# Layer with convolution, memory and block attention branches and gated MLP

A Trainium2 kernel in Tile, and a series of changes to it. Each change is traced through the code, then its result is given.

Weights stream from HBM in pieces and are cut into a high and a low float32r half, so that `mm3` forms each product from three matmuls on TensorE; gates, norms and branches use Scalar and Vector. In the up-projection the program walks a list of numbered steps: the jobs stored for a step run first, then that step's matmuls, then its `after` call. A generator given to `later` resumes one step later for each `yield`. `manual_schedule` names PE, Vector, Scalar, SP and Pool there, so each engine issues in written order, while Tile adds the waits for data and for slots. Plain pairs take eight steps each; fast pairs replace eight half-size block products by seven, using sums of the normed input that `sum_rows` builds in `tmp` tiles (eight slots) and `sum_split` cuts.

## The inputs

The reference program's inputs, by name, type and shape:

~~~text
x: float32 [1, 512, 1024]
mem: float32 [1, 256, 1024]
g_mix: float32 [1024]
w_in: float32 [1024, 6656]
b_gate: float32 [3072]
conv_w: float32 [3, 512]
conv_b: float32 [512]
moba_q_gain: float32 [64]
moba_k_gain: float32 [64]
g_mem: float32 [1024]
w_mem_kv: float32 [1024, 1024]
memq_gain: float32 [128]
memk_gain: float32 [128]
w_br_conv: float32 [512, 1024]
w_br_moba: float32 [512, 1024]
w_br_mem: float32 [512, 1024]
w_o: float32 [1024, 1024]
g_ffn: float32 [1024]
w_up: float32 [1024, 5632]
ffn_conv_w: float32 [3, 2816]
ffn_conv_b: float32 [2816]
w_down: float32 [2816, 1024]
~~~

## The kernel

This version passes the check below. Parts that the changes do not touch are left out, as marked.

~~~python
from contextlib import ExitStack
import concourse.bass as bass
import concourse.bass_isa as bass_isa
import concourse.tile as tile
from concourse import mybir
from concourse._compat import with_exitstack
F32 = mybir.dt.float32
FR = mybir.dt.float32r
AF = mybir.ActivationFunctionType
ALU = mybir.AluOpType
RED = bass_isa.ReduceOp
AX = mybir.AxisListType
P = 128
S = 512
D = 1024
KD = D // P
ML = 256
NF = 22
EPS = 1e-6
NEG = -3.0e38
LOOK = 2
AHEAD = 5
NWARM = 16
FAST = frozenset(range(6, 21))
LEAD = 7
SPILL = (14, 15, 16, 17)
PLAN = """
x0 c0 c1 x1 c2 x2 q0 q1 x0 c0 c1 Q0 x1 c2 Q1 c3 x3 x4 q2 c4 x2 q1 c3 Q2 q3 x5 x6 c5 q4 x7 x3 Q3
x4 q2 c4 Q4 q3 x5 Q5 q5 q6 q7 x6 c5 Q6 q4 x7 q5 q6 q7 m0 m1 m2 m3 c6 m4 m5 m6 m7 R0 R0 m0 R0 R0
m1 R0 c7 m2 m3 c6 R0 R0 R0 R0 R0 m4 m5 m6 m7 c7 n0 n1 n2 n3 Q7 Q7 c8 c8 n4 n5 n6 n7 s0 s1 K0 K1
c9 c9 s2 s3 N0 c10 h0 N0 c10 N0 h0 N0 h0 N0 K2 c11 h1 c11 N0 h1 h1 K3 c12 h2 c12 N0 h2 N0 h2 N0
K0 K1 V0 V1 c13 h3 c13 h3 h3 V2 V3 K2 K3 c14 h4 c14 h4 h4 V4 V5 c15 h5 c15 h5 h5 V6 V7 N0 c16 h6
c16 h6 h6 C0 h7 h7 h7
"""
VEC = {}
_c = 0
for _n, _w in (
    ("g_mix", 8), ("g_mem", 8), ("g_ffn", 8), ("b_gate", 24),
    ("conv_w", 12), ("conv_b", 4),
    ("q_gain", 1), ("k_gain", 1), ("mq_gain", 1), ("mk_gain", 1),
    ("f_w", 66), ("f_b", 22),
):
    VEC[_n] = (_c, _w)
    _c += _w
NVEC = _c
T_B, T_C, T_X, T_Q, T_K, T_V, T_QM, T_G = 0, 4, 8, 12, 16, 20, 24, 28
def weight_units():
    u = []
    def inner(m, c, nk):
        u.extend((m, k, c) for k in range(nk))
    def outer(m, cs, nk):
        u.extend((m, k, c) for k in range(nk) for c in cs)
    outer("w_in", range(T_QM, T_QM + 4), KD)
    for c in range(4):
        inner("w_mem_kv", c, KD)
    outer("w_mem_kv", range(4, 8), KD)
    for c in range(4):
        for t in (T_C, T_X, T_B):
            inner("w_in", t + c, KD)
    for p in range(4):
        if p == 3:
            outer("w_in", range(T_V, T_V + 4), KD)
        inner("w_in", T_Q + p, KD)
        inner("w_in", T_K + p, KD)
    for g, m, ahead in ((0, "w_br_conv", 0), (2, "w_br_mem", 0), (1, "w_br_moba", AHEAD)):
        n = max(ahead, 1)
        for j in range(n):
            inner("w_in", T_G + 8 * g + j, KD)
        for j in range(8):
            inner(m, j, 4)
            if n + j < 8:
                inner("w_in", T_G + 8 * g + n + j, KD)
    outer("w_o", range(4), KD)
    for c in range(4, 8):
        inner("w_o", c, KD)
    outer("w_up", (0, NF, 1, NF + 1), KD)
    for f in range(2, NF):
        if f in FAST:
            for ks in (range(4), range(4, KD)):
                for c in (f, NF + f):
                    u.extend(("w_up", k, c) for k in ks)
        else:
            inner("w_up", f, KD)
            inner("w_up", NF + f, KD)
    outer("w_down", range(4), NF)
    for c in range(4, 8):
        inner("w_down", c, NF)
    return u
def piece_sizes(n):
    s = [2, 2, 4]
    while sum(s) < n:
        s.append(min(8, n - sum(s)))
    return s
@with_exitstack
def layer_kernel(ctx: ExitStack, tc: tile.TileContext, xT, memT, vecs, ws, outT):
    nc = tc.nc
    units = weight_units()
    sizes = piece_sizes(len(units))
    cp = ctx.enter_context(tc.tile_pool(name="cp", bufs=1))
    wp = ctx.enter_context(tc.tile_pool(name="wp", bufs=3))
    tp = ctx.enter_context(tc.tile_pool(name="tp", bufs=8))
    ps = ctx.enter_context(tc.tile_pool(name="ps", bufs=1, space=bass.MemoryType.PSUM))
    hp = ctx.enter_context(tc.tile_pool(name="hp", bufs=16))
    mp = ctx.enter_context(tc.tile_pool(name="mp", bufs=8))
    ctx.enter_context(tc.manual_schedule(engines={mybir.EngineType.PE}))
    mid = ctx.enter_context(ExitStack())
    cm = mid.enter_context(tc.tile_pool(name="cm", bufs=1))
    count = [0]
    def nm(s):
        count[0] += 1
        return f"{s}_{count[0]}"
    tmps = [0]
    def tmp(n=S, dt=F32):
        i = tmps[0]
        if i is not None:
            tmps[0] = (i + 1) % 10
            if i >= 8:
                return cm.tile([P, n], dt, tag="tmp", name=nm("tmp"), bufs=2)
        return tp.tile([P, n], dt, tag="tmp", name=nm("tmp"), bufs=8)
    PSB = {"acc": 4, "s": 2, "m": 2}
    def bank(tag="acc"):
        return ps.tile([P, 512], F32, tag=tag, name=nm(tag), bufs=PSB[tag])
    warm = cm.tile([P, ML], FR, name="warm")
    nc.vector.memset(warm.bitcast(F32), 0.0)
    vec = cp.tile([P, NVEC], F32, name="vec")
    nc.scalar.dma_start(vec, vecs)
    def V(name, i=0):
        c = VEC[name][0] + i
        return vec[:, c : c + 1]
    nc.scalar.preload_act_table_set("natural_log_exp_and_others")
    eps = cp.tile([P, 1], F32, name="eps")
    nc.vector.memset(eps, EPS)
    half_b = cp.tile([P, 24], F32, name="half_b")
    tasks = []
    clock = [0]
    def spawn(gen, delay=0):
        tasks.append([clock[0] + delay, gen])
    def advance():
        clock[0] += 1
        for t in list(tasks):
            if t[0] <= clock[0]:
                try:
                    t[0] = clock[0] + next(t[1])
                except StopIteration:
                    tasks.remove(t)
    st = {"u": 0, "left": 0, "off": 0, "loaded": 0, "dram": 0, "cut": 0, "use": 0, "n": 0, "look": 0}
    raws, cuts = {}, {}
    def load_piece():
# ... lines 149 to 152 left out
        raw = wp.tile([P, 8 * P], F32, tag="raw", name=nm("raw"), bufs=3)
# ... lines 154 to 160 left out
    def cut_steps():
# ... lines 162 to 168 left out
        hi = wp.tile([P, 8 * P], FR, tag="hi", name=nm("hi"), bufs=3)
        lo = wp.tile([P, 8 * P], FR, tag="lo", name=nm("lo"), bufs=3)
# ... lines 171 to 175 left out
    def cut_piece():
        for _ in cut_steps():
            pass
    def take(want, n=1):
        for i in range(n):
            assert units[st["u"] + i] == want[i], (units[st["u"] + i], want[i])
        if st["left"] == 0:
            i = st["use"]
            st["use"] = i + 1
            while st["cut"] <= min(i + st["look"], len(sizes) - 1):
                cut_piece()
            while st["loaded"] < min(st["cut"] + 2, len(sizes)):
                load_piece()
            cuts.pop(i - 1, None)
# ... lines 190 to 197 left out
    def passed(n):
        st["n"] += n
        while st["n"] >= 4:
            st["n"] -= 4
            advance()
    def mm3(out, l, r, start, stop):
        nc.tensor.matmul(out, l[0], r[0], start=start, stop=False)
        nc.tensor.matmul(out, l[1], r[0], start=False, stop=False)
        nc.tensor.matmul(out, l[0], r[1], start=False, stop=stop)
    def split_steps(dst, src, scale=None):
        hi, lo = dst
        if scale is None:
            nc.scalar.activation(hi, src, AF.Copy)
            yield
            nc.vector.tensor_sub(lo, src, hi.bitcast(F32))
        else:
            nc.scalar.activation(hi, src, AF.Copy, scale=scale)
            yield
            nc.vector.scalar_tensor_tensor(
                lo, src, scale, hi.bitcast(F32), op0=ALU.mult, op1=ALU.subtract
            )
    def split(dst, src, scale=None):
        for _ in split_steps(dst, src, scale):
            pass
    def proj_inner(mat, col, rhs, tag="acc"):
        out = bank(tag)
        nk = len(rhs)
        for k in range(nk):
            mm3(out, take([(mat, k, col)]), rhs[k], k == 0, k == nk - 1)
            if k < nk - 1:
                passed(1)
        return out
    def proj_outer(mat, cols, rhs, tags):
        outs = [bank(t) for t in tags]
        nk = len(rhs)
        for k in range(nk):
            for o, c in zip(outs, cols):
                mm3(o, take([(mat, k, c)]), rhs[k], k == 0, k == nk - 1)
            if k < nk - 1:
                passed(len(cols))
        return outs
    def small(n):
        return tp.tile([P, n], F32, tag=f"ty{n}", name=nm("ty"), bufs=6)
    def fold(dst, src, op):
        nc.vector.tensor_reduce(
            dst, src.rearrange("p (b i) -> p b i", i=32), axis=AX.X, op=op, apply_transpose=True
        )
    def spread(dst, src):
        n = src.shape[-1]
        nc.vector.transpose(
            dst.rearrange("p (b i) -> p b i", i=32),
            src.unsqueeze(2).to_broadcast([src.shape[0], n, 32]),
        )
    def join_steps(part, op, width=P, act=True):
        def shift(n):
            swap = small(part.shape[-1])
            for a in range(0, P, n):
                dst, src = swap[a : a + n, :], part[a ^ n : (a ^ n) + n, :]
                if act:
                    nc.scalar.activation(dst, src, AF.Copy)
                else:
                    nc.vector.tensor_copy(dst, src)
            return swap
# ... lines 261 to 268 left out
    def join(part, op, width=P):
        for _ in join_steps(part, op, width):
            pass
    def root_steps(w, v):
        s = small(v.shape[-1])
        nc.scalar.activation(s, v, AF.Ln, bias=eps)
        nc.scalar.activation(s, s, AF.Exp, scale=-0.5)
        yield
        nc.vector.scalar_tensor_tensor(w, v, EPS, s, op0=ALU.add, op1=ALU.mult)
        yield
        nc.vector.scalar_tensor_tensor(w, w, -0.5, s, op0=ALU.mult, op1=ALU.mult)
        yield
        nc.vector.scalar_tensor_tensor(w, w, 1.5, s, op0=ALU.add, op1=ALU.mult)
    def inv_root(v):
        w = small(v.shape[-1])
        for _ in root_steps(w, v):
            pass
        return w
    def row_steps(out, w, mean):
        part = small(mean.shape[-1] // 32)
        fold(part, mean, ALU.add)
        yield
        yield from join_steps(part, ALU.add, act=False)
        yield
        yield from root_steps(w, part)
        yield
        spread(out, w)
    def head_norm(q, gain, wait):
        n = q.shape[-1]
        sq = tmp()[:, :n]
        nc.scalar.activation(sq, q, AF.Square, scale=P ** -0.5)
        part = small(n // 32)
        fold(part, sq, ALU.add)
        join(part, ALU.add)
        r = inv_root(part)
        yield wait
        rows = tmp()[:, :n]
        spread(rows, r)
        nc.vector.scalar_tensor_tensor(q, q, gain, rows, op0=ALU.mult, op1=ALU.mult)
    yp = mid.enter_context(tc.tile_pool(name="yp", bufs=8))
    att = mid.enter_context(ExitStack())
    vp = att.enter_context(tc.tile_pool(name="vp", bufs=8))
    sp = att.enter_context(tc.tile_pool(name="sp", bufs=2))
# ... lines 312 to 320 left out
    def load_x(k):
        xr.append(mp.tile([P, S], F32, tag="mj", name=nm("xr")))
        nc.sync.dma_start(xr[k], xT[:, k, :])
    def load_mem(k):
        mr = vp.tile([P, 2, ML], F32, tag="v", name=nm("mr"))
        nc.sync.dma_start(mr, memT[:, k : k + 2, :])
        mraw.extend([mr[:, 0, :], mr[:, 1, :]])
    for step in "xwwxwxxwxxwxxmwmmm":
        if step == "x":
            load_x(len(xr))
        elif step == "w":
            load_piece()
        else:
            load_mem(len(mraw))
    ss_x = vp.tile([P, S], F32, tag="v", name="ss_x")
    rb = cm.tile([P, S], F32, name="rb")
    spots = [("st", 9)] * 8 + [("ph", 4)] * 3 + [("pl", 4)] * 3 + [("S", 2)] * 2
    spots = iter(spots)
    def spot():
        tag, n = next(spots)
        return sp.tile([P, 1280 if tag == "S" else S], FR, tag=tag, name=nm("xs"), bufs=n)[:, :S]
# ... lines 342 to 344 left out
    ss_m = sp.tile([P, ML], F32, tag="mb", name="ss_m", bufs=2)
    rmb = sp.tile([P, ML], F32, tag="mb", name="rmb", bufs=2)
    rmw = cp.tile([P, 8], F32, name="rmw")
    rmcol = cp.tile([P, 2], F32, name="rmcol")
    qacc = [bank("acc") for _ in range(4)]
    mh, hx, qm_n, kk, km, vm = ([] for _ in range(6))
    def x_split(k):
        xs.append((spot(), spot()))
        yield from split_steps(xs[k], xr[k], V("g_mix", k))
    def m_split(k):
        t = yp.tile([P, 2 * ML], FR, tag="yb", name=nm("mh"), bufs=8)
        mh.append((t[:, :ML], t[:, ML:]))
        yield from split_steps(mh[k], mraw[k], V("g_mem", k))
    def x_square(k):
        t = tmp() if k else ss_x
        nc.scalar.activation(t, xr[k], AF.Square, scale=D ** -0.5)
        yield
        if k:
            nc.vector.tensor_add(ss_x, ss_x, t)
    def m_square(k):
        t = tmp()[:, :ML] if k else ss_m
        nc.scalar.activation(t, mraw[k], AF.Square, scale=D ** -0.5)
        if k:
            nc.gpsimd.tensor_add(ss_m, ss_m, t)
        yield
    def q_scale(i):
        q = yp.tile([P, S], F32, tag="yr", name=nm("qmn"), bufs=7)
        nc.vector.tensor_mul(q, qacc[i], rb)
        qm_n.append(q)
        yield
    def h_steps(k):
        hl = tuple(hp.tile([P, S], FR, tag="h", name=nm("h")) for _ in range(2))
        nc.vector.scalar_tensor_tensor(
            xr[k], xr[k], V("g_mix", k), rb, op0=ALU.mult, op1=ALU.mult
        )
        yield
        hx.append(hl)
        yield from split_steps(hl, xr[k])
    def qm(k):
        for c in range(4):
            if k == KD - 1 and c == 2:
                yield
            mm3(qacc[c], take([("w_in", k, T_QM + c)]), xs[k], k == 0, k == KD - 1)
        yield
    def mem_k(c):
        acc = bank("s" if c < 2 else "acc")
        for k in range(KD):
            mm3(acc[:, :ML], take([("w_mem_kv", k, c)]), mh[k], k == 0, k == KD - 1)
        kk.append(tmp()[:, :ML])
        yield
        nc.scalar.activation(kk[c], acc[:, :ML], AF.Copy)
    vacc = []
    def mem_v(k):
        if k == 0:
            vacc.extend(bank("acc") for _ in range(2))
        w = take([("w_mem_kv", k, 4 + c) for c in range(4)], 4)
        for t in range(2):
            l = tuple(a[:, t * P : (t + 1) * P] for a in mh[k])
            mm3(vacc[t], l, w, k == 0, k == KD - 1)
        yield
    first = []
    def conv_c(i):
        first.append(proj_inner("w_in", T_C, xs))
        yield
    begin = {
        "x": x_split, "m": m_split, "q": x_square, "n": m_square, "h": h_steps,
        "c": lambda i: cut_steps(), "Q": qm, "K": mem_k, "V": mem_v, "C": conv_c, "s": q_scale,
        "R": lambda i: row_steps(rb, small(16), ss_x), "N": lambda i: row_steps(rmb, rmw, ss_m),
    }
    steps = {}
# ... lines 415 to 423 left out
    def mem_values():
        for a in range(4):
            r = slice(32 * a, 32 * a + 32)
            nc.scalar.activation(rmcol[r, :], rmw[r, a:8:4], AF.Copy)
        for t in range(2):
            hl = tuple(vp.tile([P, S], FR, tag="v", name=nm("vm")) for _ in range(2))
            split(hl, vacc[t], rmcol[:, t : t + 1])
            vm.append(hl)
        yield 1
    spawn(mem_values(), 1)
    def mem_key(i):
        t = vp.tile([P, 2 * ML], FR, tag="v", name=nm("km"))
        hl = (t[:, :ML], t[:, ML : 2 * ML])
        km.append(hl)
        nc.vector.tensor_mul(kk[i], kk[i], rmb)
        yield from head_norm(kk[i], V("mk_gain"), 2)
        split(hl, kk[i])
# ... lines 441 to 443 left out
    def mem_head(i):
        qh = (
            sp.tile([P, S], FR, tag="st", name=nm("qmh"), bufs=9),
            sp.tile([P, S], FR, tag="st", name=nm("qml"), bufs=9),
# ... lines 448 to 451 left out
        sb = sp.tile([P, 1280], F32, tag="S", name=nm("S"), bufs=2)
# ... lines 453 to 459 left out
        mb = sp.tile([P, S], F32, tag="mb", name=nm("mb"), bufs=2)
        nc.gpsimd.partition_all_reduce(mb, mx, P, RED.max)
        pr = []
        for t in range(2):
# ... lines 464 to 466 left out
            hl = tuple(
                sp.tile([P, S], FR, tag=g, name=nm(g), bufs=4) for g in ("ph", "pl")
# ... lines 469 to 481 left out
        y = yp.tile([P, S], F32, tag="yr", name=nm("ymem"), bufs=7)
# ... lines 483 to 488 left out
    def conv3(u, w, b):
        t = tmp()
        nc.scalar.activation(t, u[:, 0:S], AF.Identity, bias=b, scale=w[0])
        nc.vector.scalar_tensor_tensor(t, u[:, 1 : S + 1], w[1], t, op0=ALU.mult, op1=ALU.add)
        nc.vector.scalar_tensor_tensor(t, u[:, 2 : S + 2], w[2], t, op0=ALU.mult, op1=ALU.add)
        return t
    y_conv = []
    for c in range(4):
        src = xs if c == 0 else hx
        cc = tmp()
        if c == 0:
            nc.vector.tensor_mul(cc, first[0], rb)
            nc.vector.tensor_mul(cc, cc, rb)
        else:
            nc.scalar.activation(cc, proj_inner("w_in", T_C + c, src), AF.Copy)
        passed(1)
        acc = proj_inner("w_in", T_X + c, src)
        u = tp.tile([P, S + 2], F32, tag="u", name=nm("u"), bufs=2)
# ... lines 507 to 514 left out
        hl = tuple(yp.tile([P, S], FR, tag="yb", name=nm("yc"), bufs=8) for _ in range(2))
# ... lines 516 to 519 left out
    def halves(j):
        return slice(64 * j, 64 * j + 64), slice(64 - 64 * j, 128 - 64 * j)
    def pair(p):
        part = small(32)
        for i, first in enumerate((T_Q, T_K)):
            t = mp.tile([P, S], F32, tag="mj", name=nm("qkn"))
# ... lines 526 to 540 left out
    def values():
# ... lines 542 to 549 left out
        for t in range(4):
            tiles = []
            for i in range(2):
                w = vp.tile([P, S], FR, tag="v", name=nm("v"))
# ... lines 554 to 561 left out
    OFF = (0, 512, 896, 1152)
    pairs, qs = {}, {}
    def moba_head(h):
# ... lines 565 to 567 left out
        if j == 0:
            qs[p] = tuple(
                sp.tile([P, S], FR, tag="st", name=nm(n), bufs=9)
# ... lines 571 to 579 left out
        k2 = sp.tile([P, S], FR, tag="st", name=nm("k2"), bufs=9)
# ... lines 581 to 583 left out
        sb = sp.tile([P, 1280], F32, tag="S", name=nm("S"), bufs=2)
        for t in range(4):
            q0 = min(P * t, 256)
            n = S - q0
            acc = bank("s")
# ... lines 589 to 606 left out
        mb = sp.tile([P, S], F32, tag="mb", name=nm("mb"), bufs=2)
        nc.gpsimd.partition_all_reduce(mb, mx, P, RED.max)
        acc = None
        for t in range(4):
            w = S - P * t
            q0 = min(P * t, 256)
            n = S - q0
            a = sb[:, OFF[t] : OFF[t] + w]
            nc.vector.tensor_sub(a, a, mb[:, P * t :])
            nc.scalar.activation(a, a, AF.Exp, scale=0.125)
        for t in range(4):
            w = S - P * t
            q0 = min(P * t, 256)
            n = S - q0
            a = sb[:, OFF[t] : OFF[t] + w]
            hl = tuple(
                sp.tile([P, S], FR, tag=g, name=nm(g), bufs=4) for g in ("ph", "pl")
# ... lines 624 to 636 left out
            if t in (1, 3):
                yield 6 if t == 1 else 1
            else:
                last = hl
                continue
            if acc is None:
                acc = bank("m")
            for i, x in ((t - 1, last), (t, hl)):
                c0 = 256 * (p % 2) + P * j
                l = vt[i][p // 2][:, c0 : c0 + P]
                i0 = min(P * i, 256)
                for b in x:
                    nc.tensor.matmul(
                        acc[:, i0:], l, b[:, : S - i0],
                        start=i == 0 and b is x[0], stop=i == 3 and b is x[1],
                    )
        if j == 0:
            y = yp.tile([P, S], F32, tag="yr", name=nm("ym"), bufs=7)
# ... lines 655 to 669 left out
    def gate(g, j, z):
        acc = proj_inner("w_in", T_G + 8 * g + j, hx)
        i = 8 * g + j
        nc.scalar.activation(z, acc, AF.Tanh, bias=half_b[:, i : i + 1], scale=0.5)
        passed(1)
    def branch(g, mat, y, last=None, zs=()):
        zs = list(zs)
        for j in range(8):
# ... lines 678 to 681 left out
            acc = proj_inner(mat, j, y)
            if merged[j] is None:
                merged[j] = mp.tile([P, S], F32, tag="mj", name=nm("mj"))
                nc.vector.scalar_tensor_tensor(
                    merged[j], z, 1.0, acc, op0=ALU.add, op1=ALU.mult
                )
            else:
                nc.vector.scalar_tensor_tensor(z, z, 1.0, acc, op0=ALU.add, op1=ALU.mult)
                nc.vector.tensor_add(merged[j], merged[j], z)
            if last is not None:
                last(j)
            passed(1)
            if len(zs) < 8:
                zs.append(tmp())
                gate(g, len(zs) - 1, zs[-1])
    def split_y(src):
        out = []
        for a in src:
            hl = tuple(yp.tile([P, S], FR, tag="yb", name=nm("yb"), bufs=8) for _ in range(2))
            split(hl, a)
            out.append(hl)
        return out
    branch(0, "w_br_conv", y_conv)
    branch(2, "w_br_mem", split_y(y_mem))
    zs = []
    for j in range(AHEAD):
        zs.append(yp.tile([P, S], F32, tag="yr", name=nm("z"), bufs=7) if j < 3 else tmp())
        gate(1, j, zs[j])
    while tasks:
        advance()
    y_moba = split_y([pairs[p][0] for p in range(4)])
    att.close()
    op = mid.enter_context(tc.tile_pool(name="op", bufs=16))
    xres = op.tile([P, KD, S], F32, tag="xres", name="xres", bufs=1)
    nc.sync.dma_start(xres, xT)
    mg = []
    def merged_done(j):
        hl = tuple(op.tile([P, S], FR, tag="mg", name=nm("mg")) for _ in range(2))
        split(hl, merged[j], 0.5)
        mg.append(hl)
    branch(1, "w_br_moba", y_moba, merged_done, zs)
    x2, h2 = [], []
    ss_2 = yp.tile([P, S], F32, tag="yr", name="ss_2", bufs=7)
    dp = ctx.enter_context(tc.tile_pool(name="dp", bufs=1, space=bass.MemoryType.DRAM))
    x2d = dp.tile([KD, P, S], F32, name="x2d")
    md = {f: dp.tile([P, S], F32, name=f"md{f}") for f in SPILL}
    def residual(acc, k):
        x = mp.tile([P, S], F32, tag="mj", name=nm("x2"))
        nc.vector.tensor_add(x, acc, xres[:, k, :])
        hl = tuple(hp.tile([P, S], FR, tag="h", name=nm("h2")) for _ in range(2))
        split(hl, x, V("g_ffn", k))
        nc.sync.dma_start(x2d[k], x)
        x2.append(x)
        h2.append(hl)
        if k == 0:
            nc.scalar.activation(ss_2, x, AF.Square, scale=D ** -0.5)
        else:
            sq = tmp()
            nc.scalar.activation(sq, x, AF.Square, scale=D ** -0.5)
            nc.vector.tensor_add(ss_2, ss_2, sq)
    for k, acc in enumerate(proj_outer("w_o", range(4), mg, ["acc"] * 4)):
        residual(acc, k)
    for c in range(4, 8):
        residual(proj_inner("w_o", c, mg, tag="s"), c)
    mid.close()
    tmps[0] = None
    H = S // 2
    KH = KD // 2
    fm = ctx.enter_context(tc.tile_pool(name="fm", bufs=NF - 8 - len(SPILL), reuse_waits="tile"))
    fast = ExitStack()
    fs = fast.enter_context(tc.tile_pool(name="fs", bufs=1, reuse_waits="tile"))
    r2b = fs.tile([P, 2 * S], F32, tag="sx", name="r2b", bufs=3)[:, :S]
    mf = {}
    def taps(f):
        return [V("f_w", NF * i + f) for i in range(3)], V("f_b", f)
    up = ExitStack()
    up.enter_context(
        tc.manual_schedule(
            engines={
                mybir.EngineType.DVE, mybir.EngineType.Activation, mybir.EngineType.SP,
                mybir.EngineType.Pool,
            }
        )
    )
    steps = []
    jobs = {}
    now = [-1]
    def at(i, job):
        jobs.setdefault(max(i, now[0] + 1), []).append(job)
    def later(gen, wait=1):
        def go():
            if next(gen, "end") is None:
                at(now[0] + 1, go)
        if wait:
            at(now[0] + wait, go)
        else:
            go()
    assert st["left"] == 0 and st["cut"] == st["use"] + 2 and st["loaded"] == st["cut"] + 2
    base = st["cut"]
    done = {-1}
    PLACES = 6
    ends = [-1, -1, -1, -1, 3, 7]
    wanted = []
    cutn = [0]
    n_up = 2 * (NF - 2) + 2
    def load_next():
        while st["loaded"] - base < n_up:
            i = st["loaded"]
            m = i - base
            if m % 2 == 0:
                pool, before, bufs = fs, m - 4 if m > 4 else -1, 2
            else:
                pool, before, bufs = wp, {3: -1, 5: -1, 7: 0, 9: 1}.get(m, m - 8), 1
                if m % 8 == 3:
                    pool = fs
            if before not in done:
                break
            if pool is fs:
                tag = ("ra", "rb")[m % 2]
                raw = fs.tile([P, 8 * P], F32, tag=tag, name=nm(tag), bufs=bufs)
                d0 = st["dram"]
                nc.sync.dma_start(raw, ws[d0 : d0 + 8 * P * P].rearrange("(p c) -> p c", p=P))
                st["dram"] = d0 + 8 * P * P
                raws[i] = raw
                st["loaded"] = i + 1
            else:
                load_piece()
    def raw_done(i):
        done.add(i)
        load_next()
    def place(n):
        i = cutn[0]
        cutn[0] = i + 1
        pool = fs if i % PLACES in (1, 2, 3) else wp
        return tuple(
            pool.tile([P, 8 * P], FR, tag=t, name=nm(t), bufs=3)[:, :n] for t in ("hi", "lo")
        )
    def cut_at(first, last, src, raw=None, by_dma=False, lead=LEAD, known=None):
        out = []
        def high():
            a = src()
            n = a.shape[-1]
            out.extend(place(n))
            nc.scalar.activation(out[0], a, AF.Copy)
            if not by_dma:
                return
            nc.scalar.activation(out[1], a, AF.Copy, scale=-1.0)
            for c in range(0, n, 4 * P):
                c = slice(c, c + 4 * P)
                nc.gpsimd.dma_start(out[1][:, c], a[:, c], accum_op=ALU.add)
            if raw is not None:
                raw_done(raw)
        def low():
            nc.vector.tensor_sub(out[1], src(), out[0].bitcast(F32))
            if raw is not None:
                raw_done(raw)
        def put(h):
            if known:
                known(h)
            at(h, high)
            if not by_dma:
                at(h + 1, low)
        wanted.append((first - lead, last, put))
        return out
    def cut_raw(i, first, last, by_dma=False, lead=LEAD):
        return cut_at(first, last, lambda: raws[base + i], i, by_dma, lead)
    def put_cuts():
        h = 0
        for early, last, put in sorted(wanted, key=lambda w: w[0]):
            h = max(h, early, ends[-PLACES] + 1)
            ends.append(last)
            put(h)
    def blocks(hl, k, n=1):
        return tuple(a[:, k * P : (k + n) * P] for a in hl)
    accs = []
    def outer_step(w, k, i):
        def go():
            if not accs:
                accs.extend(bank("acc") for _ in range(4))
            for j in (i, i + 1):
                mm3(accs[j], blocks(w, 4 * (k % 2) + j), h2[k], k == 0, k == KD - 1)
        return go
    at(0, lambda: nc.scalar.preload_act_table_set("natural_log_exp_and_others"))
    for i in range(4):
        w = list(cuts.pop(base - 2 + i)) if i < 2 else cut_raw(i - 2, 4 * i, 4 * i + 3, lead=8)
        for k in (2 * i, 2 * i + 1):
            for j in (0, 2):
                steps.append((outer_step(w, k, j), None))
    chain = row_steps(r2b, small(16), ss_2)
    def factors(n):
        for _ in range(n):
            next(chain, None)
    at(0, lambda: factors(6))
    at(1, lambda: factors(9))
    hn = [None] * KD
    def norm(k):
        nc.vector.scalar_tensor_tensor(
            x2[k], x2[k], V("g_ffn", k), r2b, op0=ALU.mult, op1=ALU.mult
        )
    def norm_split(k):
        hn[k] = tuple(hp.tile([P, S], FR, tag="h", name=nm("hn")) for _ in range(2))
        split(hn[k], x2[k])
    for k in range(KD):
        at(2 + k // 2, lambda k=k: norm(k))
        at(max(6 + k // 2, 2 * k + 2), lambda k=k: norm_split(k))
    def taps_of(f, u, b):
        ws, bias = taps(f)
        t = tmp()
        nc.scalar.activation(t, u[:, 0:S], AF.Identity, bias=bias, scale=ws[0])
        yield
        for i in (1, 2):
            nc.vector.scalar_tensor_tensor(
                t, u[:, i : S + i], ws[i], t, op0=ALU.mult, op1=ALU.add
            )
        yield
        nc.scalar.activation(t, t, AF.Silu)
        yield
        gate_up(f, b, t)
    def gate_up(f, b, t):
        if f in SPILL:
            nc.vector.tensor_mul(t, b, t)
            nc.sync.dma_start(md[f], t)
            mf[f] = None
            return
        n = sum(m is not None for m in mf.values())
        pool, tag = (fm, "mf") if n < NF - 8 - len(SPILL) else (mp, "mj")
        m = pool.tile([P, S], F32, tag=tag, name=nm("mf"))
        nc.vector.tensor_mul(m, b, t)
        mf[f] = m
    us = [tp.tile([P, S + 2], F32, tag="u", name=nm("u"), bufs=2) for _ in range(2)]
    for u in us:
        nc.gpsimd.memset(u[:, 0:2], 0.0)
    def padded():
        us.append(us.pop(0))
        return us[-1]
    def first_pairs():
        for f in range(2):
            u, b = padded(), tmp()
            nc.vector.tensor_mul(u[:, 2 : S + 2], accs[2 * f], r2b)
            nc.vector.tensor_mul(b, accs[2 * f + 1], r2b)
            later(taps_of(f, u, b), 0)
    at(16, first_pairs)
    sums = [[] for _ in range(4)]
    raw_sums = {}
    def sum_rows(k):
        if k % 2 == 0:
            raw_sums[k] = [tmp() for _ in range(4)]
        top, low, c = x2[k], x2[k + KH], slice(H * (k % 2), H * (k % 2) + H)
        t1, t2, t3, t4 = (r[:, c] for r in raw_sums[k & ~1])
        nc.vector.tensor_sub(t1, top[:, H:], top[:, :H])
        nc.vector.tensor_sub(t2, low[:, H:], t1)
        yield
        nc.vector.tensor_sub(t3, low[:, H:], top[:, H:])
        nc.vector.tensor_sub(t4, low[:, :H], t2)
    def sum_split(k, n):
        hl = tuple(fs.tile([P, S], FR, tag="t", name=nm("t"), bufs=16) for _ in range(2))
        split(hl, raw_sums[k][n])
        sums[n].extend(tuple(a[:, H * i : H * i + H] for a in hl) for i in range(2))
    for k in range(KH):
        later_at = 24 + 8 * (k // 2) + 2 * (k % 2)
        at(later_at, lambda k=k: later(sum_rows(k), 0))
    for k in range(0, KH, 2):
        for n in range(4):
            at(28 + 4 * k + n, lambda k=k, n=n: sum_split(k, n))
    def rows(k0, c0):
        return [tuple(a[:, c0 : c0 + H] for a in hn[k]) for k in range(k0, k0 + KH)]
    def plain_pair(f):
        tags = ("acc", "acc") if f % 2 else ("s", "m")
        ws, bias = taps(f)
        box = {}
        def mms(w, h, j):
            def go():
                if j == 0:
                    box[h] = bank(tags[h])
                for k in (2 * j, 2 * j + 1):
                    mm3(box[h], blocks(w, k), hn[k], k == 0, k == KD - 1)
            return go
        def conv():
            acc, t = box[0], tmp()
            box["t"] = t
            nc.scalar.activation(t, acc, AF.Identity, bias=bias, scale=ws[2])
            yield
            for i in (1, 2):
                nc.vector.scalar_tensor_tensor(
                    t[:, i:], acc[:, : S - i], ws[2 - i], t[:, i:], op0=ALU.mult, op1=ALU.add
                )
            yield
            nc.scalar.activation(t, t, AF.Silu)
        for h in range(2):
            s = len(steps)
            by_dma = f < min(FAST) and (h == 1 or f < 4)
            w = cut_raw(2 * (f - 2) + 2 + h, s, s + 3, by_dma, LEAD + 4 if by_dma else LEAD)
            after = (lambda: later(conv(), 0), lambda: gate_up(f, box[1], box["t"]))[h]
            for j in range(4):
                steps.append((mms(w, h, j), after if j == 3 else None))
    def product(out, w, o, r, first):
        for k in range(KH):
            l = blocks(w, o + k)
            for x, (a, b) in enumerate(((l[0], r[k][0]), (l[1], r[k][0]), (l[0], r[k][1]))):
                nc.tensor.matmul(
                    out[:, :H], a, b, start=first and k == 0 and x == 0,
                    stop=k == KH - 1 and x == 2, skip_group_check=not first,
                )
    def fast_head(f):
        tags = ("acc",) * 4 if f % 2 else ("s", "m", "s", "m")
        s = len(steps)
        i1 = 2 * (f - 2) + 2
        n = KH * P
        q = {}
        def sums_1():
            r1, r2 = raws[base + i1], raws[base + i1 + 1]
            q["sx"] = fs.tile([P, 2 * n], F32, tag="sx", name=nm("sx"), bufs=3)
            nc.vector.tensor_sub(q["sx"][:, n:], r1[:, :n], r1[:, n:])
            nc.gpsimd.dma_start(r1[:, n:], r2[:, n:], accum_op=ALU.add)
        def sums_2():
            nc.vector.tensor_sub(q["sx"][:, :n], raws[base + i1 + 1][:, n:], q["sx"][:, n:])
        def sums_at(h):
            at(h - 2, sums_1)
            at(h - 1, sums_2)
        wx = cut_at(s, s + 1, lambda: q["sx"], known=sums_at)
        w1 = cut_raw(i1, s + 2, s + 3, lead=LEAD - 1)
        def p6():
            q["y"], q["z"], q["x"], q["w"] = (bank(t) for t in tags)
            q["v"] = tmp()
            product(q["y"], wx, 0, sums[1], True)
        def p6_done():
            nc.scalar.activation(q["v"][:, :H], q["y"][:, :H], AF.Copy)
        def p1_done():
            v = q["v"]
            nc.vector.tensor_add(v[:, H:], q["x"][:, :H], v[:, :H])
            nc.vector.tensor_add(v[:, :H], q["z"][:, :H], v[:, H:])
        def p5_done():
            q["b"] = tmp()
            nc.vector.tensor_add(q["b"][:, H:], q["w"][:, :H], q["v"][:, :H])
        steps.extend((
            (p6, p6_done),
            (lambda: product(q["z"], wx, KH, sums[2], True), None),
            (lambda: product(q["x"], w1, 0, rows(0, 0), True), p1_done),
            (lambda: product(q["w"], w1, KH, sums[0], True), p5_done),
        ))
        return q
    def fast_tail(f, q):
        t = len(steps)
        i2 = 2 * (f - 2) + 3
        n = KH * P
        def sums_4():
            sx = q["sx"]
            nc.vector.tensor_sub(sx[:, :n], raws[base + i2][:, :n], sx[:, :n])
        w2 = cut_raw(i2, t, t + 1, by_dma=True, lead=LEAD + 3)
        w4 = cut_at(t + 2, t + 2, lambda: q["sx"][:, :n], known=lambda h: at(h - 2, sums_4))
        def p4_done():
            nc.vector.tensor_add(q["b"][:, :H], q["z"][:, :H], q["v"][:, H:])
            q["u"] = padded()
        def p2_done():
            nc.scalar.activation(q["u"][:, 2 : H + 2], q["x"][:, :H], AF.Copy)
        def p3_done():
            nc.vector.tensor_add(q["u"][:, H + 2 :], q["w"][:, :H], q["v"][:, H:])
            later(taps_of(f, q["u"], q["b"]), 0)
        steps.extend((
            (lambda: product(q["z"], w2, KH, sums[3], False), p4_done),
            (lambda: product(q["x"], w2, 0, rows(KH, 0), False), p2_done),
            (lambda: product(q["w"], w4, 0, rows(KH, H), False), p3_done),
        ))
    tail = None
    for f in range(2, NF - 1):
        this = (f, fast_head(f)) if f in FAST else plain_pair(f)
        if tail:
            fast_tail(*tail)
        tail = this
    if tail:
        fast_tail(*tail)
    assert NF - 1 not in FAST and cutn[0] == 0
    end = len(steps)
    last = [cut_raw(n_up - 2 + i, end + 4 * i, end + 4 * i + 3) for i in range(2)]
    put_cuts()
    load_next()
    while jobs or now[0] < end - 1:
        now[0] += 1
        for job in jobs.pop(now[0], ()):
            job()
        if now[0] < end:
            go, after = steps[now[0]]
            go()
            if after:
                after()
    up.close()
    fast.close()
    i = base + n_up - 2
    cuts.update({i: tuple(last[0]), i + 1: tuple(last[1])})
    st.update(u=st["u"] + 8 * (2 * NF - 2), use=i, cut=i + 2, look=1)
    conv_acc = proj_inner("w_up", NF - 1, hn, tag="s")
    ws_, bias = taps(NF - 1)
# ... lines 1074 to 1082 left out
    fd = ctx.enter_context(tc.tile_pool(name="fd", bufs=2 * NF - 16, reuse_waits="tile"))
    mlp = []
    for f in SPILL:
        mf[f] = fd.tile([P, S], F32, tag="mf", name=nm("mf"), bufs=len(SPILL))
        nc.sync.dma_start(mf[f], md[f])
    for f in range(NF):
        pool, tag = (fd, "m") if f < NF - 8 else (hp, "h")
        hl = tuple(pool.tile([P, S], FR, tag=tag, name=nm("m")) for _ in range(2))
        split(hl, mf[f])
        mlp.append(hl)
    def stream(c):
        x = tmp()
        nc.sync.dma_start(x, x2d[c])
        return x
    def finish(acc, c, o, cols=slice(0, S)):
        nc.vector.tensor_add(o[:, cols], acc[:, cols], o[:, cols])
        nc.sync.dma_start(outT[c * P : (c + 1) * P, cols], o[:, cols])
# ... lines 1100 to 1118 left out
def kernel(**inputs):
# ... lines 1120 to 1123 left out
    def chunks(v):
        return v.reshape(-1, P).T
    vec = np.concatenate(
        [
            chunks(a["g_mix"]), chunks(a["g_mem"]), chunks(a["g_ffn"]), chunks(a["b_gate"]),
            chunks(a["conv_w"].reshape(-1)), chunks(a["conv_b"]),
            np.tile(a["moba_q_gain"], 2)[:, None], np.tile(a["moba_k_gain"], 2)[:, None],
# ... lines 1131 to 1145 left out
    def chan_major(v):
        return v[0].T.reshape(KD, P, -1).transpose(1, 0, 2)
# ... lines 1148 to 1152 left out
    args = [
        nc.dram_tensor(n, v.shape, mybir.dt.from_np(v.dtype), kind="ExternalInput").ap()
        for n, v in arrays.items()
    ]
    args.append(nc.dram_tensor("outT", (D, S), F32, kind="ExternalOutput").ap())
# ... lines 1158 to 1162 left out
~~~

## The check

Each version is built for the chip and then run in the instruction-level simulator with its race detector on. The run must end, and the outputs must be finite and agree with the reference within bounds. A version can fail by a data race (a PSUM bank conflict among them), a semaphore race, a deadlock, NaN or inf, wrong values, a read of memory that it has not written, or a refusal by the build. The simulator fills memory that was never written with NaN and refuses most reads of bytes that still belong to an earlier tile. Tile gives a tile its slot at its first write; tiles of one tag take their slots in the order in which the code first writes them, while other ready work may be reordered; a deadlock over slots is found when the kernel is built.

## Change 1, to the kernel above

~~~diff
--- before.py
+++ after.py
@@ -21,7 +21,7 @@
 LOOK = 2
 AHEAD = 5
 NWARM = 16
-FAST = frozenset(range(6, 21))
+FAST = frozenset(range(5, 21))
 LEAD = 7
 SPILL = (14, 15, 16, 17)
 PLAN = """
@@ -889,12 +889,14 @@
         t = tmp()
         nc.scalar.activation(t, u[:, 0:S], AF.Identity, bias=bias, scale=ws[0])
         yield
+        yield
         for i in (1, 2):
             nc.vector.scalar_tensor_tensor(
                 t, u[:, i : S + i], ws[i], t, op0=ALU.mult, op1=ALU.add
             )
         yield
         nc.scalar.activation(t, t, AF.Silu)
+        yield
         yield
         gate_up(f, b, t)
     def gate_up(f, b, t):
@@ -938,7 +940,7 @@
         split(hl, raw_sums[k][n])
         sums[n].extend(tuple(a[:, H * i : H * i + H] for a in hl) for i in range(2))
     for k in range(KH):
-        later_at = 24 + 8 * (k // 2) + 2 * (k % 2)
+        later_at = 20 + 6 * (k // 2) + 2 * (k % 2)
         at(later_at, lambda k=k: later(sum_rows(k), 0))
     for k in range(0, KH, 2):
         for n in range(4):
~~~

The change makes pair 5 a fast pair, adds two idle steps to `taps_of`, and starts `sum_rows` earlier while `sum_split` keeps its steps. Two things are to be checked: whether every `tmp` tile written by `sum_rows` or `conv` finds one of eight slots whose last reader is issued earlier, and whether `sums[1]` is complete before `p6` of pair 5 reads it.

`taps_of` now has five `yield` lines, so the four `tmp` tiles that `first_pairs` writes at step 16, a `b` and a `t` per pair, are last read by `gate_up` in step 21. `conv` of pair 2 takes a fifth at step 19 and holds it until step 23. `sum_rows(0)` writes `t1` and `t2` at step 20 and `t3` at step 21, which makes eight.

`nc.vector.tensor_sub(t4, low[:, :H], t2)` then needs a ninth. Its job entered `jobs` before the loop, so it runs ahead of both `taps_of` jobs at steps 20 and 21. The subtraction waits for a slot, the slot waits for the multiply in `gate_up`, and that multiply stands behind the subtraction on Vector. The other four tiles are read later still, so the circle is closed. A second overflow lies at step 27, where `conv` of pair 3 finds eight `raw_sums` tiles held, but Vector stops before it.

`sums[1]` is completed by `sum_split(2, 1)` at step 37, ahead of `p6` at step 40.

Verdict: it deadlocks.

Result: the version deadlocked.

~~~text
DeadlockException: Deadlock detected!
Tile ra_978_4857 (needed by I-4858, InstDMACopy from kernel.py::803) is waiting for a slot of tag 'ra' of pool 'fs' (bufs=2); all of that tag's slots are held by ra_929_4615, ra_947_4703.
Tile tmp_964_4785 (needed by I-4798, InstTensorTensor from kernel.py::937) is waiting for a slot of tag 'tmp' of pool 'tp' (bufs=8); all of that tag's slots are held by tmp_953_4733, tmp_954_4736, tmp_955_4738, tmp_956_4741, tmp_960_4780, tmp_961_4782, tmp_962_4783, tmp_963_4784.
If the tiles on a line above must be live at the same time, raise bufs= for their tag or give some of them another tag.
  line 1160, in kernel: with tile.TileContext(nc, schedule_with_timeline_sim=True) as tc:
~~~

## Change 2, to the kernel above

~~~diff
--- before.py
+++ after.py
@@ -942,7 +942,7 @@
         at(later_at, lambda k=k: later(sum_rows(k), 0))
     for k in range(0, KH, 2):
         for n in range(4):
-            at(28 + 4 * k + n, lambda k=k, n=n: sum_split(k, n))
+            at(27 + 3 * k + n, lambda k=k, n=n: sum_split(k, n))
     def rows(k0, c0):
         return [tuple(a[:, c0 : c0 + H] for a in hn[k]) for k in range(k0, k0 + KH)]
     def plain_pair(f):
~~~

The change moves the `sum_split` calls earlier, from steps `28 + 4 * k + n` to `27 + 3 * k + n`, and leaves `sum_rows` where it was. Two things are to be checked: whether `sum_rows(1)` has written each `raw_sums[0]` tile before its split, and whether `sum_rows(3)` has written the second half of each `raw_sums[2]` tile before `sum_split` reads it.

`sum_rows(1)` starts at step 26: it writes the second halves of `t1` and `t2` there and of `t3` and `t4` at step 27, after its `yield`. The splits of `raw_sums[0]` now come at steps 27, 28, 29 and 30. Each follows both halves of its tile, so this place holds.

`sum_rows(2)` writes columns 0 to 255 of `raw_sums[2][0]` at step 32. `sum_rows(3)` writes columns 256 to 511 at step 34. `sum_split(2, 0)` falls at 27 + 6 + 0 = 33, and `nc.scalar.activation(hi, src, AF.Copy)` reads all 512 columns. The write comes later in the program, so no dependency makes the read wait for it. The upper half still holds bytes of an earlier `tmp` tile of that slot.

`sum_split(2, 2)` at step 35 is early as well, since its job was stored before the resumed `sum_rows(3)` that writes `t3` in that step. Step 33 is met first. A chip would put stale values into `sums[0]`.

Verdict: it reads memory that it has not written, or goes out of bounds.

Result: the version read memory that it had not written, or went out of bounds.

~~~text
RuntimeError: Attempt to read data for sbuf tensor tmp_987_4915 (id: 854) accessed memory that's potentially conflicting with
  - tmp_955_4738 (line 119, id: 826)
~~~

## Change 3, to the kernel above

~~~diff
--- before.py
+++ after.py
@@ -21,7 +21,7 @@
 LOOK = 2
 AHEAD = 5
 NWARM = 16
-FAST = frozenset(range(6, 21))
+FAST = frozenset(range(5, 21))
 LEAD = 7
 SPILL = (14, 15, 16, 17)
 PLAN = """
@@ -889,12 +889,14 @@
         t = tmp()
         nc.scalar.activation(t, u[:, 0:S], AF.Identity, bias=bias, scale=ws[0])
         yield
+        yield
         for i in (1, 2):
             nc.vector.scalar_tensor_tensor(
                 t, u[:, i : S + i], ws[i], t, op0=ALU.mult, op1=ALU.add
             )
         yield
         nc.scalar.activation(t, t, AF.Silu)
+        yield
         yield
         gate_up(f, b, t)
     def gate_up(f, b, t):
@@ -938,11 +940,11 @@
         split(hl, raw_sums[k][n])
         sums[n].extend(tuple(a[:, H * i : H * i + H] for a in hl) for i in range(2))
     for k in range(KH):
-        later_at = 24 + 8 * (k // 2) + 2 * (k % 2)
+        later_at = 20 + 6 * (k // 2) + 2 * (k % 2)
         at(later_at, lambda k=k: later(sum_rows(k), 0))
     for k in range(0, KH, 2):
         for n in range(4):
-            at(28 + 4 * k + n, lambda k=k, n=n: sum_split(k, n))
+            at(24 + 3 * k + n, lambda k=k, n=n: sum_split(k, n))
     def rows(k0, c0):
         return [tuple(a[:, c0 : c0 + H] for a in hn[k]) for k in range(k0, k0 + KH)]
     def plain_pair(f):
~~~

The change makes pair 5 a fast pair, adds two idle steps to `taps_of`, and moves both `sum_rows` and `sum_split` earlier. Two things are to be checked: whether both halves of each `raw_sums` tile are written before its `sum_split`, and whether the eight `tmp` slots cover the tiles of `first_pairs`, `conv` and `sum_rows` without a write waiting on a reader issued later.

`sum_rows(0)` writes the first halves at steps 20 and 21, and `sum_rows(1)` the second halves at 22 and 23; the splits of `raw_sums[0]` run at 24 to 27. For `raw_sums[2]` the writes fall at 26, 27, 28 and 29 and the splits at 30 to 33. Every split follows both halves of its tile.

For the slots, `first_pairs` writes four `tmp` tiles at step 16. With five `yield` lines in `taps_of`, `gate_up` reads them in step 21. `conv` of pair 2 adds a fifth at step 19, read until step 23. `t1` and `t2` at step 20 and `t3` at step 21 bring the count to eight.

`nc.vector.tensor_sub(t4, low[:, :H], t2)` asks for a ninth. The `sum_rows` job was stored before the loop, so in steps 20 and 21 it precedes the `taps_of` jobs. Vector's queue is strict FIFO, as the Trainium skill's page "PSUM — Partial Sum Buffer" states. The subtraction waits for the multiply in `gate_up` to free a slot, and that multiply waits behind the subtraction.

Verdict: it deadlocks.

Result: the version deadlocked.

~~~text
DeadlockException: Deadlock detected!
Tile ra_984_4869 (needed by I-4870, InstDMACopy from kernel.py::803) is waiting for a slot of tag 'ra' of pool 'fs' (bufs=2); all of that tag's slots are held by ra_929_4615, ra_947_4703.
Tile tmp_964_4785 (needed by I-4798, InstTensorTensor from kernel.py::937) is waiting for a slot of tag 'tmp' of pool 'tp' (bufs=8); all of that tag's slots are held by tmp_953_4733, tmp_954_4736, tmp_955_4738, tmp_956_4741, tmp_960_4780, tmp_961_4782, tmp_962_4783, tmp_963_4784.
If the tiles on a line above must be live at the same time, raise bufs= for their tag or give some of them another tag.
  line 1160, in kernel: with tile.TileContext(nc, schedule_with_timeline_sim=True) as tc:
~~~

## Change 4, to the kernel above

~~~diff
--- before.py
+++ after.py
@@ -21,7 +21,7 @@
 LOOK = 2
 AHEAD = 5
 NWARM = 16
-FAST = frozenset(range(6, 21))
+FAST = frozenset(range(5, 21))
 LEAD = 7
 SPILL = (14, 15, 16, 17)
 PLAN = """
@@ -780,7 +780,7 @@
     base = st["cut"]
     done = {-1}
     PLACES = 6
-    ends = [-1, -1, -1, -1, 3, 7]
+    ends = [-1, 3, 7, -1, -1, -1]
     wanted = []
     cutn = [0]
     n_up = 2 * (NF - 2) + 2
@@ -812,7 +812,7 @@
     def place(n):
         i = cutn[0]
         cutn[0] = i + 1
-        pool = fs if i % PLACES in (1, 2, 3) else wp
+        pool = wp if i % PLACES < 3 else fs
         return tuple(
             pool.tile([P, 8 * P], FR, tag=t, name=nm(t), bufs=3)[:, :n] for t in ("hi", "lo")
         )
@@ -889,12 +889,14 @@
         t = tmp()
         nc.scalar.activation(t, u[:, 0:S], AF.Identity, bias=bias, scale=ws[0])
         yield
+        yield
         for i in (1, 2):
             nc.vector.scalar_tensor_tensor(
                 t, u[:, i : S + i], ws[i], t, op0=ALU.mult, op1=ALU.add
             )
         yield
         nc.scalar.activation(t, t, AF.Silu)
+        yield
         yield
         gate_up(f, b, t)
     def gate_up(f, b, t):
@@ -938,11 +940,11 @@
         split(hl, raw_sums[k][n])
         sums[n].extend(tuple(a[:, H * i : H * i + H] for a in hl) for i in range(2))
     for k in range(KH):
-        later_at = 24 + 8 * (k // 2) + 2 * (k % 2)
+        later_at = 20 + 6 * (k // 2) + 2 * (k % 2)
         at(later_at, lambda k=k: later(sum_rows(k), 0))
     for k in range(0, KH, 2):
         for n in range(4):
-            at(28 + 4 * k + n, lambda k=k, n=n: sum_split(k, n))
+            at(24 + 3 * k + n, lambda k=k, n=n: sum_split(k, n))
     def rows(k0, c0):
         return [tuple(a[:, c0 : c0 + H] for a in hn[k]) for k in range(k0, k0 + KH)]
     def plain_pair(f):
@@ -969,7 +971,7 @@
             nc.scalar.activation(t, t, AF.Silu)
         for h in range(2):
             s = len(steps)
-            by_dma = f < min(FAST) and (h == 1 or f < 4)
+            by_dma = f < min(FAST) and (h == 1 or f == 3)
             w = cut_raw(2 * (f - 2) + 2 + h, s, s + 3, by_dma, LEAD + 4 if by_dma else LEAD)
             after = (lambda: later(conv(), 0), lambda: gate_up(f, box[1], box["t"]))[h]
             for j in range(4):
~~~

The change makes pair 5 fast, lengthens `taps_of` by two steps, moves `sum_rows` and `sum_split` earlier, reorders the cut places, and alters `by_dma`. Two things are to be checked: whether each `tmp` tile of `sum_rows` gets a slot whose last reader, `gate_up` included, is issued before its first write, and whether `ends` matches the pool order in `place`.

`first_pairs` at step 16 writes two `b` and two `t` tiles. `taps_of` resumes once a step through five `yield` lines, so `gate_up` multiplies each `b` by its `t` in step 21. `conv` of pair 2 writes a fifth `tmp` tile at step 19 for the `gate_up` of step 23. `sum_rows(0)` starts at step 20 with `t1` and `t2`, and goes on to `t3` in step 21: eight tiles, eight slots.

Next is `nc.vector.tensor_sub(t4, low[:, :H], t2)`. Its job was stored before the loop, so in steps 20 and 21 it comes ahead of the `taps_of` jobs. No held tile has had its last reader: four await `gate_up` in this step, one step 23, and `t1` to `t3` the splits from step 24. All those last readers follow on Vector, which is held at the subtraction, so neither side can move.

`ends` does match `place`: places 0 to 2 are `wp`, where two earlier cuts are read until steps 3 and 7, and places 3 to 5 are unused `fs` slots.

Verdict: it deadlocks.

Result: the version deadlocked.

~~~text
DeadlockException: Deadlock detected!
Tile ra_984_4867 (needed by I-4868, InstDMACopy from kernel.py::803) is waiting for a slot of tag 'ra' of pool 'fs' (bufs=2); all of that tag's slots are held by ra_941_4669, ra_947_4701.
Tile tmp_964_4783 (needed by I-4796, InstTensorTensor from kernel.py::937) is waiting for a slot of tag 'tmp' of pool 'tp' (bufs=8); all of that tag's slots are held by tmp_953_4731, tmp_954_4734, tmp_955_4736, tmp_956_4739, tmp_960_4778, tmp_961_4780, tmp_962_4781, tmp_963_4782.
If the tiles on a line above must be live at the same time, raise bufs= for their tag or give some of them another tag.
  line 1160, in kernel: with tile.TileContext(nc, schedule_with_timeline_sim=True) as tc:
~~~

## Change 5, to the kernel above

~~~diff
--- before.py
+++ after.py
@@ -780,7 +780,7 @@
     base = st["cut"]
     done = {-1}
     PLACES = 6
-    ends = [-1, -1, -1, -1, 3, 7]
+    ends = [-1, 3, 7, -1, -1, -1]
     wanted = []
     cutn = [0]
     n_up = 2 * (NF - 2) + 2
@@ -812,7 +812,7 @@
     def place(n):
         i = cutn[0]
         cutn[0] = i + 1
-        pool = fs if i % PLACES in (1, 2, 3) else wp
+        pool = wp if i % PLACES < 3 else fs
         return tuple(
             pool.tile([P, 8 * P], FR, tag=t, name=nm(t), bufs=3)[:, :n] for t in ("hi", "lo")
         )
@@ -889,12 +889,14 @@
         t = tmp()
         nc.scalar.activation(t, u[:, 0:S], AF.Identity, bias=bias, scale=ws[0])
         yield
+        yield
         for i in (1, 2):
             nc.vector.scalar_tensor_tensor(
                 t, u[:, i : S + i], ws[i], t, op0=ALU.mult, op1=ALU.add
             )
         yield
         nc.scalar.activation(t, t, AF.Silu)
+        yield
         yield
         gate_up(f, b, t)
     def gate_up(f, b, t):
@@ -938,11 +940,11 @@
         split(hl, raw_sums[k][n])
         sums[n].extend(tuple(a[:, H * i : H * i + H] for a in hl) for i in range(2))
     for k in range(KH):
-        later_at = 24 + 8 * (k // 2) + 2 * (k % 2)
+        later_at = 22 + 6 * (k // 2) + 2 * (k % 2)
         at(later_at, lambda k=k: later(sum_rows(k), 0))
     for k in range(0, KH, 2):
         for n in range(4):
-            at(28 + 4 * k + n, lambda k=k, n=n: sum_split(k, n))
+            at(27 + 3 * k + n, lambda k=k, n=n: sum_split(k, n))
     def rows(k0, c0):
         return [tuple(a[:, c0 : c0 + H] for a in hn[k]) for k in range(k0, k0 + KH)]
     def plain_pair(f):
@@ -969,7 +971,7 @@
             nc.scalar.activation(t, t, AF.Silu)
         for h in range(2):
             s = len(steps)
-            by_dma = f < min(FAST) and (h == 1 or f < 4)
+            by_dma = f < min(FAST) and (h == 1 or f == 3)
             w = cut_raw(2 * (f - 2) + 2 + h, s, s + 3, by_dma, LEAD + 4 if by_dma else LEAD)
             after = (lambda: later(conv(), 0), lambda: gate_up(f, box[1], box["t"]))[h]
             for j in range(4):
~~~

The change reorders the cut places, narrows `by_dma`, lengthens `taps_of` by two steps, and moves `sum_rows` and `sum_split` earlier, with `FAST` unchanged. Two things are to be checked: whether `ends` names the last reader of the `wp` or `fs` slot that each `place` call reuses, and whether the live `tmp` tiles of `first_pairs`, `conv` and `sum_rows` fit eight slots in issue order.

Two earlier cuts occupy two of the three `wp` slots; `outer_step` reads them in steps 0 to 3 and 4 to 7. `place` now gives calls 0, 1 and 2 to `wp` and 3, 4 and 5 to `fs`, and `ends` starts `[-1, 3, 7, -1, -1, -1]`: one free `wp` slot, two that fall free after steps 3 and 7, three unused `fs` slots. Later, `ends[-PLACES]` belongs to the call six back in the same pool, with two of that pool between, so three slots suffice. Pair 2's first cut, no longer by DMA, is written at steps 9 and 10 and read from 16.

`first_pairs` holds four `tmp` tiles from step 16 to `gate_up` in step 21, and `conv` of pair 2 a fifth from 19 to 23. `sum_rows(0)` begins at step 22, after the four are read, and reaches five tiles in step 23. With `conv` of pair 3 and `raw_sums[2]` the count peaks at six in steps 28 and 29. In the fast pairs, where `gate_up` also comes two steps later, the `v`, `b` and `t` tiles reach at most six. The halves are complete by steps 25 and 31, before the splits from 27 and 33.

Verdict: it passes the check.

Result: the version passed the check.

## Change 6, on top of change 5

~~~diff
--- before.py
+++ after.py
@@ -21,7 +21,7 @@
 LOOK = 2
 AHEAD = 5
 NWARM = 16
-FAST = frozenset(range(6, 21))
+FAST = frozenset(range(5, 21))
 LEAD = 7
 SPILL = (14, 15, 16, 17)
 PLAN = """
@@ -940,7 +940,7 @@
         split(hl, raw_sums[k][n])
         sums[n].extend(tuple(a[:, H * i : H * i + H] for a in hl) for i in range(2))
     for k in range(KH):
-        later_at = 22 + 6 * (k // 2) + 2 * (k % 2)
+        later_at = 24 + 8 * (k // 2) + 2 * (k % 2)
         at(later_at, lambda k=k: later(sum_rows(k), 0))
     for k in range(0, KH, 2):
         for n in range(4):
~~~

The change makes pair 5 a fast pair and returns `sum_rows` to steps `24 + 8 * (k // 2) + 2 * (k % 2)`, with `sum_split` kept at `27 + 3 * k + n`. Two things are to be checked: whether `sum_rows` has written both halves of every `raw_sums` tile before `sum_split` reads it, and whether `sums` is filled before the products of pair 5 use it.

`sum_rows` runs at steps 24, 26, 32 and 34, each call finishing `t3` and `t4` one step later. For `raw_sums[0]` the second halves land at 26 and 27 and the splits run at 27 to 30, each after its tile is whole. For `raw_sums[2]`, `sum_rows(2)` fills columns 0 to 255 of tile 0 at step 32 and `sum_rows(3)` columns 256 to 511 at step 34.

`sum_split(2, 0)` is stored for 27 + 3 * 2 + 0 = 33. Its `nc.scalar.activation(hi, src, AF.Copy)` takes the full 512 columns, one step before the upper half is written. Tile orders the later write behind this read, not the reverse, so the read meets bytes of an earlier `tmp` tile. `sum_split(2, 2)` at step 35 also precedes the resumed `sum_rows(3)` that writes `t3` in that step, but step 33 is reached first.

The `sums` lists have four entries each after step 36, and `p6` of pair 5 runs at step 40. The lists are full in time, yet half of one `sums[0]` cut comes from stale bytes.

Verdict: it reads memory that it has not written, or goes out of bounds.

Result: the version read memory that it had not written, or went out of bounds.

~~~text
RuntimeError: Attempt to read data for sbuf tensor tmp_988_4916 (id: 855) accessed memory that's potentially conflicting with
  - tmp_955_4736 (line 119, id: 826)
~~~
